# A change to a kernel

A Trainium2 kernel in raw Bass. Each change is traced through the code before it is run; then its result is given, and at the end why.

## The inputs

From the reference program:

~~~python
D_MODEL = 1024
BATCH = 1
SEQ = 512
DEPTH = 2
N_META = 16
BLOCK = 128
HEAD_DIM = 64
RWKV_WIDTH = D_MODEL // 2
FOX_WIDTH = D_MODEL - RWKV_WIDTH
RWKV_HEADS = RWKV_WIDTH // HEAD_DIM
FOX_HEADS = FOX_WIDTH // HEAD_DIM
D_FF = 2816
LORA_DECAY = 64
LORA_A = 64
LORA_V = 32
LORA_G = 160
NORM_EPS = 1e-6
LNX_EPS = 64e-5
NEG_INF = -1e30
N_RWKV_COLS = 3 * RWKV_WIDTH + LORA_DECAY + LORA_A + LORA_G
N_FOX_COLS = 3 * FOX_WIDTH + FOX_HEADS
N_COLS = N_RWKV_COLS + N_FOX_COLS
kernel_name = 'hybrid_rwkv7_fox_macaron_trunk'
_drawn_inputs = setup_inputs
def setup_inputs(seed: int = 0) -> dict:
    key = jax.random.key(seed)
    ks = jax.random.split(key, 24)
    f32 = jnp.float32
    def nrm(k, shape, scale):
        return jax.random.normal(k, shape, f32) * scale
    def unif(k, shape, lo, hi):
        return jax.random.uniform(k, shape, f32, lo, hi)
    dm1 = DEPTH - 1
    return {
        'x': nrm(ks[0], (BATCH, SEQ, D_MODEL), 1.0),
        'meta_tokens': nrm(ks[1], (N_META, D_MODEL), 1.0),
        'norm_gains': 1.0 + nrm(ks[2], (DEPTH, 6, D_MODEL), 0.02),
        'ffn_w_in': nrm(ks[3], (DEPTH, 2, D_MODEL, 2 * D_FF), D_MODEL ** -0.5),
        'ffn_w_out': nrm(ks[4], (DEPTH, 2, D_FF, D_MODEL), D_FF ** -0.5),
        'w_in': nrm(ks[5], (DEPTH, D_MODEL, N_COLS), D_MODEL ** -0.5),
        'w_in_vres': nrm(ks[6], (dm1, D_MODEL, LORA_V), D_MODEL ** -0.5),
        'shift_mu': unif(ks[7], (DEPTH, N_RWKV_COLS), 0.0, 1.0),
        'shift_mu_vres': unif(ks[8], (dm1, LORA_V), 0.0, 1.0),
        'decay_up': nrm(ks[9], (DEPTH, LORA_DECAY, RWKV_WIDTH), 0.1),
        'decay_bias': unif(ks[10], (DEPTH, RWKV_WIDTH), -6.0, -1.0),
        'iclr_up': nrm(ks[11], (DEPTH, LORA_A, RWKV_WIDTH), 0.5 * LORA_A ** -0.5),
        'iclr_bias': nrm(ks[12], (DEPTH, RWKV_WIDTH), 0.1),
        'gate_up': nrm(ks[13], (DEPTH, LORA_G, RWKV_WIDTH), LORA_G ** -0.5),
        'vres_up': nrm(ks[14], (dm1, LORA_V, RWKV_WIDTH), 0.5 * LORA_V ** -0.5),
        'vres_bias': 1.0 + nrm(ks[15], (dm1, RWKV_WIDTH), 0.1),
        'k_k': 0.85 + nrm(ks[16], (DEPTH, RWKV_WIDTH), 0.02),
        'k_a': 1.0 + nrm(ks[17], (DEPTH, RWKV_WIDTH), 0.02),
        'r_k': nrm(ks[18], (DEPTH, RWKV_HEADS, HEAD_DIM), 0.1),
        'ln_x_w': 1.0 + nrm(ks[19], (DEPTH, RWKV_WIDTH), 0.02),
        'ln_x_b': nrm(ks[20], (DEPTH, RWKV_WIDTH), 0.02),
        'forget_bias': unif(ks[21], (DEPTH, FOX_HEADS), 1.0, 6.0),
        'fox_out_gain': 1.0 + nrm(ks[22], (DEPTH, FOX_WIDTH), 0.02),
        'w_out': nrm(ks[23], (DEPTH, D_MODEL, D_MODEL), D_MODEL ** -0.5),
    }
def setup_inputs(seed=0):
    import zlib
    import numpy as np
    out = dict(_drawn_inputs(seed))
    spreads = {}
    factors = {'shift_mu_vres': 29.776,
     'iclr_bias': 3.054,
     'vres_bias': 142.48,
     'k_k': 29.22,
     'k_a': 5.579,
     'ln_x_w': 27.061,
     'ln_x_b': 59.755,
     'fox_out_gain': 12.986,
     'w_in_vres': 8.0,
     'vres_up': 8.0}
    for name, (base, spread) in spreads.items():
        noise = np.random.default_rng([zlib.crc32(name.encode()), seed]).standard_normal(out[name].shape)
        drawn = base * np.exp(spread * noise) if base else spread * noise
        out[name] = __import__('jax').numpy.asarray(drawn.astype(out[name].dtype))
    for name, factor in factors.items():
        out[name] = (out[name] * factor).astype(out[name].dtype)
    return out
~~~

## The kernel

This version passes the check below. Parts that the changes do not touch are left out, as marked.

~~~python
from contextlib import ExitStack
import numpy as np
import concourse.bass as bass
from concourse import mybir
D_MODEL = 1024
SEQ = 512
N_META = 16
DEPTH = 2
D_FF = 2816
HEAD = 64
WIDTH = 512
P = 128
T = SEQ + N_META
HT = T // 2
DT = D_MODEL // P
WT = WIDTH // P
# ... lines 17 to 20 left out
LAST = T - (N_CHUNK - 1) * CHUNK
QT = [0, 107, 214, 321, 428, 528]
NQ = len(QT) - 1
HEADS = WIDTH // HEAD
NORM_EPS = 1e-6
# ... lines 26 to 31 stand in the diff
FFN_UNITS = 2 * (FH + DT)
PROJ_UNITS = 14
WO_UNITS = DT // 2
LAYER_UNITS = 2 * FFN_UNITS + PROJ_UNITS + WO_UNITS
QF, KF, VF, R, K, V, WA, GD, MISC = 0, 4, 8, 12, 16, 20, 24, 25, 26
N_TILES = 27
FORGET_ROW = 64
GAIN, MU = 0, 6 * DT
DBIAS = MU + N_TILES - R
IBIAS, VBIAS, KKG, KAG, RKG, LNW, LNB, FOXG = (DBIAS + WT * n for n in range(1, 9))
FBIAS = FOXG + WT
N_PAR = FBIAS + 1
LEVELS = 6
IDENT, ONES, HEADSUM, CAUSAL, PAIRMASK = 0, 128, 256, 384, 512
LEVEL = PAIRMASK + 256
RESET = LEVEL + LEVELS * P
N_CONST = RESET + T
# ... lines 49 to 53 left out
def build(nc, h_in, ffn_in, ffn_out, proj, w_out, lora, params, consts, out):
    ctx = ExitStack()
    with ctx:
        def sb(name, shape, dt=F32):
            return ctx.enter_context(nc.sbuf_tensor(name, shape, dt))
        def sem(name):
            return ctx.enter_context(nc.semaphore(name))
        h = sb("h", [P, DT, T])
        raw = sb("raw", [P, 2, UNIT])
        v_first = sb("v_first", [P, WT, T])
        cst = sb("cst", [P, N_CONST])
        prm = sb("prm", [P, DEPTH * N_PAR])
        root = sb("root", [P, T])
        rs_pre = sb("rs_pre", [P, T])
        rs_post = sb("rs_post", [P, T])
# ... lines 69 to 73 left out
        with ExitStack() as low:
            def lo_sb(name, shape, dt=F32):
                return low.enter_context(nc.sbuf_tensor(name, shape, dt))
# ... lines 77 to 80 left out
            c_tok = lo_sb("c_tok", [P, NQ, HEADS])
# ... lines 82 to 93 left out
        with ExitStack() as f:
            def ff_sb(name, shape, dt=F32):
                return f.enter_context(nc.sbuf_tensor(name, shape, dt))
# ... lines 97 to 104 left out
        aa = sb("aa", [P, WT, T])
        ll = sb("ll", [P, WT, T])
        kk = sb("kk", [P, WT, T])
        bonus = sb("bonus", [P, WT, T])
        ps = ctx.enter_context(nc.psum_tensor("ps", [P, 8, 512], F32))
        def spread(ap, n):
            return ap.unsqueeze(1).broadcast_to([ap.shape[0], n, ap.shape[1]])
        def tile(i, n=1):
            return tiles[:, i * T:(i + n) * T]
        def group(i, c0=0, c1=T, p0=0, p1=P):
            return tiles[p0:p1, i * T:(i + WT) * T].rearrange("p (m t) -> p m t", m=WT)[:, :, c0:c1]
# ... lines 116 to 128 stand in the diff
        e_fwd = [e_all[:, q, 0:WT * (CHUNK + 1)].rearrange("p (m t) -> p m t", m=WT) for q in range(2)]
        e_bwd = [e_all[:, q, WT * (CHUNK + 1):].rearrange("p (m t) -> p m t", m=WT) for q in range(2)]
        shifted = [ll[:, 0:3, :].rearrange("p m t -> p (m t)")[:, q * 532:q * 532 + T + 1] for q in range(2)]
        delta = [kk[:, q, :] for q in range(2)]
        def par(l, col, p0=0, p1=P):
            return prm[p0:p1, l * N_PAR + col:l * N_PAR + col + 1]
        ident = cst[:, IDENT:IDENT + P]
        ones = cst[:, ONES:ONES + P]
        headsum = cst[:, HEADSUM:HEADSUM + P]
        ident4 = spread(ident, WT)
        def pair(b):
            return ps[:, b:b + 2, 0:HT]
        def halves(ap):
            return ap.rearrange("p (a t) -> p a t", a=2)
# ... lines 143 to 150 left out
        w_split = sem("w_split")
        unit_done = sem("unit_done")
        evacuated = sem("evacuated")
# ... lines 154 to 170 left out
        tiles_ready = sem("tiles_ready")
        dve_step = sem("dve_step")
        act_step = sem("act_step")
        shift_zero = sem("shift_zero")
        fg_exp = sem("fg_exp")
        fg_abs = sem("fg_abs")
        c_ready = sem("c_ready")
        c_turned = sem("c_turned")
        c_tok_ready = sem("c_tok_ready")
# ... lines 180 to 195 left out
        lora_in = sem("lora_in")
        ksq_ready = sem("ksq_ready")
        decay_done = sem("decay_done")
        iclr_done = sem("iclr_done")
        vres_done = sem("vres_done")
        knorm_done = sem("knorm_done")
        decay_sig = sem("decay_sig")
# ... lines 203 to 209 stand in the diff
        bd_zero = sem("bd_zero")
        e_ready = sem("e_ready")
        ar_built = sem("ar_built")
        bkv_built = sem("bkv_built")
# ... lines 214 to 248 left out
        v_mixed = sem("v_mixed")
# ... lines 250 to 254 left out
        def unit_base(l, phase):
            return l * LAYER_UNITS + {"a": 0, "proj": FFN_UNITS, "wo": FFN_UNITS + PROJ_UNITS,
                                      "b": FFN_UNITS + PROJ_UNITS + WO_UNITS}[phase]
# ... lines 258 to 315 left out
        def _(pe):
# ... lines 317 to 347 left out
            def start_unit(u, base):
                pe.wait_ge(w_split, u + (base + 1))
                wait(pe, evacuated, u + (base - 1))
            def both(bank, w, x, first=True, last=True):
                for half in range(2):
                    ins = product(ps[:, bank + half, 0:HT], w, x[:, half * HT:(half + 1) * HT], first, last)
                return ins
            def statistics(l, n, units_before):
                s = 6 * l + n
                wait(pe, evacuated, units_before)
# ... lines 358 to 360 left out
                both(norm_bank(l, n), ones, sqb[:, (DT - 1) % 2, :], False, True).then_inc(stat_done, 1)
# ... lines 362 to 387 left out
            def projection(l):
                base = unit_base(l, "proj")
                def unit(k, i):
# ... lines 391 to 396 left out
                        statistics(l, 2, base)
                    for m, ins in enumerate(products):
                        if k == 1 and m == 0:
                            pe.wait_ge(root_ready, 6 * l + 3)
# ... lines 401 to 407 stand in the diff
                    ins = pe.transpose(ps[0:n, 4 + j // 4, (j % 4) * P:(j % 4 + 1) * P], c_all[:, QT[j]:QT[j + 1]], ident)
                ins.then_inc(c_turned, 1)
                pe.wait_ge(c_tok_ready, l + 1)
            def attend(l, pr, n_piece):
                pairs = pr + l * WT
                step = pairs * (2 * NQ)
                def scores(s):
                    j, a = divmod(s, 2)
                    nk = QT[j + 1]
# ... lines 417 to 420 left out
                    else:
                        pe.wait_ge(score_read, step + (s if wide else s - 1))
# ... lines 423 to 426 left out
                def turn(s):
                    j, a = divmod(s, 2)
                    n = QT[j + 1] - QT[j]
                    pe.wait_ge(diag_ready, step + (s + 1))
                    if s == 0:
                        pe.wait_ge(vz_ready, pairs + 1)
                    else:
                        pe.wait_ge(prob_t_ready, step + s)
# ... lines 435 to 438 left out
                def values(s):
                    j, a = divmod(s, 2)
                    n = QT[j + 1] - QT[j]
                    pe.wait_ge(prob_t_ready, step + (s + 1))
                    if a == 0 and j:
                        pe.wait_ge(att_read, pairs * NQ + j)
# ... lines 445 to 450 left out
                if n_piece in (1, 3):
# ... lines 452 to 455 left out
                    both(4, ones, c_one[:, a, :]).then_inc(c_spread, 1)
                elif n_piece == 2:
                    pe.wait_ge(v_copied, pairs + 1)
                    for j in range(NQ):
                        n = QT[j + 1] - QT[j]
                        ins = pe.transpose(ps[0:n, 6 + j // 4, (j % 4) * P:(j % 4 + 1) * P], v_pair[:, QT[j]:QT[j + 1]], ident)
# ... lines 462 to 464 left out
                elif n_piece > 4:
                    s, kind = step_piece(n_piece)
                    if kind == 0 and s + 1 < 2 * NQ:
                        scores(s + 1)
                    elif kind == 1:
                        turn(s)
# ... lines 471 to 476 stand in the diff
                    n = WT * l + m
                    todo = [(WA, decay_done, decay_sig, n), (WA, iclr_done, iclr_sig, n), (MISC, vres_done, vres_sig, n - WT)]
                    for i, (src, done, read, count) in enumerate(todo[:3 if l else 2]):
                        if m:
                            pe.wait_ge(read, count)
                        both(2 * i, lora_w[:, i * WIDTH + m * P:i * WIDTH + (m + 1) * P], tile(src)).then_inc(done, 1)
                    pe.wait_ge(ksq_ready, n + 1)
# ... lines 484 to 496 stand in the diff
                if l:
                    pe.wait_ge(vres_sig, WT * l)
                pe.wait_ge(bd_zero, 2 * (l + 1))
                def chunk(c, b, n, beside):
# ... lines 501 to 504 left out
                    for pr in range(WT):
                        if pr >= 2:
                            pe.wait_ge(gram_ready, cc * WT + (pr - 1))
                        for i in range(2):
                            ins = product(ps[:, pr % 2, i * 256:(i + 1) * 256], bkv[:, b, pr, i * P:(i + 1) * P], ar[:, b, pr, :])
# ... lines 510 to 573 left out
            def head_outputs(l):
# ... lines 575 to 586 left out
                def variance(m):
# ... lines 588 to 590 left out
                    both(2 * (m % 2), headsum, aa[:, m, :]).then_inc(var_done, 1)
                def gate(m):
# ... lines 593 to 596 left out
                    both(b, gate_w[:, WIDTH + m * P:WIDTH + (m + 1) * P], tile(MISC), False, True).then_inc(g_done, 1)
# ... lines 598 to 634 left out
                units(pe, WO_UNITS, unit)
                statistics(l, 3, base + WO_UNITS - 1)
                pe.wait_ge(root_ready, 6 * l + 4)
            pe.wait_ge(cst_loaded, 16)
# ... lines 639 to 645 stand in the diff
                mixer_out(l)
                ffn(l, "b", 2 * l + 1, 4 * l + 3, 4)
        @block.scalar
        def _(act):
            eps_pre, eps_half, eps_lnx, one = (eps[:, n:n + 1] for n in range(4))
            def copy(dst, src):
                return act.activation(dst, src, ACT.Copy)
            def split_hi(cols, base, k, i=0):
# ... lines 654 to 656 left out
                copy(w_hi[:, slot(base, k), 0:cols], raw[:, slot(base, k), 0:cols]).then_inc(hi_ready, 1)
            def square(s, k, i, ap):
                if k == 0:
                    wait(act, stat_done, s)
                    act.activation(acc[:, :], ap, ACT.Square).then_inc(sq_ready, 1)
                else:
                    wait(act, acc_added, i * 2 + ((DT - 2) * s + max(k - 2, 0)))
                    act.activation(sqb[:, k % 2, :], ap, ACT.Square).then_inc(sq_ready, 1)
            def load_ln(n):
                act.activation(warm[:, n:n + 1], one, ACT.Ln)
            def inverse_root(l, n, scale, bias):
                count = 6 * l + n + 1
                act.wait_ge(stat_done, count)
                act.activation(halves(root[:, :]), pair(norm_bank(l, n)), ACT.Ln, bias=bias, scale=scale).then_inc(root_ready, 1)
                act.wait_ge(root_ready, count)
                act.activation((rs_pre, rs_post)[n % 2][:, :], root[:, :], ACT.Exp, scale=-0.5).then_inc(rs_ready, 1)
            def prepare(l, g, n, units_before):
                wait(act, unit_done, units_before)
                for m in range(DT):
# ... lines 676 to 679 left out
                    act.activation(x_hi[:, m, :], h[:, m, :], ACT.Copy, scale=par(l, GAIN + n * DT + m)).then_inc(x_hi_ready, 1)
                    square(6 * l + n, m, 0, h[:, m, :])
            def ffn(l, which, f, n):
                for fh in range(2):
                    base = unit_base(l, which) + fh * (FH + DT)
                    def unit_in(k, i):
# ... lines 686 to 695 left out
                        copy(hid_hi[:, u, :], hid[:, q, :]).then_inc(hid_hi_ready, 1)
                    def unit_out(k, i):
# ... lines 698 to 702 left out
                        if fh == 1:
                            act.wait_ge(evacuated, u + (base + FH + 1))
# ... lines 705 to 712 left out
            def projection(l):
                base = unit_base(l, "proj")
                def unit(k, i):
                    if 0 < k < PROJ_UNITS - 1:
                        split_hi(UNIT // 2 if k == PROJ_UNITS - 2 else UNIT, base, k + 1, i)
# ... lines 718 to 735 stand in the diff
                def exponent(s):
                    j, a = divmod(s, 2)
                    n = QT[j + 1] - QT[j]
                    act.wait_ge(max_ready, step + (s + 1))
                    if s >= 2:
                        act.wait_ge(prob_turned, step + (s - 1))
                    act.activation(prob[0:n, a, 0:QT[j + 1]], score[0:n, a, 0:QT[j + 1]], ACT.Exp,
                                   bias=neg_max[0:n, a:a + 1], accum_out=row_sum[0:n, a:a + 1]).then_inc(prob_ready, 1)
                def by_key(s):
                    j, a = divmod(s, 2)
                    n = QT[j + 1] - QT[j]
                    act.wait_ge(prob_turned, step + (s + 1))
                    if j:
                        act.wait_ge(att_done, pairs * NQ + j)
# ... lines 750 to 754 left out
                if n_piece == 0:
                    for a in range(2):
                        rows = slice(a * HEAD, (a + 1) * HEAD)
                        act.activation(qz[rows, a, :], tiles[rows, bass.ds((pr + QF) * T, T)], ACT.Copy, scale=HEAD ** -0.5).then_inc(q_ready, 1)
                    copy(v_pair[:, :], tiles[:, bass.ds((pr + VF) * T, T)]).then_inc(v_copied, 1)
                elif n_piece in (1, 3):
                    act.wait_ge(c_spread, pairs * 2 + (n_piece // 2 + 1))
                    copy(halves(c_key[:, n_piece // 2, :]), pair(4)).then_inc(c_key_ready, 1)
                elif n_piece == 2:
                    act.wait_ge(v_turned, pairs + 1)
                    for a in range(2):
                        cols = slice(a * HEAD, (a + 1) * HEAD)
                        copy(vz[0:QT[1], a, 0:4, cols], ps[0:QT[1], 6, :].rearrange("p (j c) -> p j c", j=4)[:, :, cols])
                        ins = copy(vz[0:T - QT[4], a, 4, cols], ps[0:T - QT[4], 7, cols])
# ... lines 769 to 771 left out
                else:
                    s, kind = step_piece(n_piece)
                    if kind == 0 and s + 1 < 2 * NQ:
                        exponent(s + 1)
                    elif kind == 1:
# ... lines 777 to 802 stand in the diff
                act.wait_ge(att_zero, l + 1)
                def prepare_chunk(c, b, n):
                    tokens = bass.ds(c * CHUNK, n)
                    act.activation(e_fwd[b][:, :, 1:n + 1], ll[:, :, tokens], ACT.Exp, scale=-DECAY)
                    act.activation(e_bwd[b][:, :, 0:n], ll[:, :, tokens], ACT.Exp, scale=DECAY).then_inc(e_ready, 1)
                    for a in range(2):
                        ins = copy(bkv[a * HEAD:(a + 1) * HEAD, b, :, 2 * P + a * HEAD:2 * P + a * HEAD + n],
                                   group(V, p0=a * HEAD, p1=(a + 1) * HEAD)[:, :, tokens])
                    ins.then_inc(v_built, 1)
                def copy4(dst, bank):
                    return copy(dst, ps[:, bank, :].rearrange("p (m c) -> p m c", m=WT))
                def chunk(c, b, n, following, beside):
                    cc = c + l * N_CHUNK
                    for pr in range(WT):
                        act.wait_ge(turned, cc * WT + (pr + 1))
                        copy(tok[:, pr, :], ps[:, 2 + pr % 2, 0:3 * P]).then_inc(tok_ready, 1)
# ... lines 819 to 840 left out
                def pair_of_chunks(pr, last):
# ... lines 842 to 844 left out
                    act.wait_ge(att_done, (pr + l * WT) * NQ + NQ)
# ... lines 846 to 848 left out
            def head_outputs(l):
                g, n = 4 * l + 2, WT * l
                def inv_root(dst, bank, bias, read):
                    act.activation(halves(dst), pair(bank), ACT.Ln, bias=bias, scale=1.0 / HEAD).then_inc(read, 1)
                act.wait_ge(mean_done, n + 1)
                for m in range(WT):
                    act.activation(ll[:, m, :], tile(QF + m), ACT.Square).then_inc(fsq_ready, 1)
                for m in range(WT):
                    act.wait_ge(oc_ready, n + m + 1)
                    act.activation(aa[:, m, :], tile(R + m), ACT.Square).then_inc(osq_ready, 1)
# ... lines 859 to 861 left out
                for m in range(WT):
                    act.activation(ll[:, m, :], ll[:, m, :], ACT.Exp, scale=-0.5).then_inc(frs_ready, 1)
                for m in range(WT):
# ... lines 865 to 867 left out
                    act.activation(aa[:, m, :], aa[:, m, :], ACT.Exp, scale=-0.5).then_inc(ors_ready, 1)
# ... lines 869 to 871 left out
            def operands(m, g, n):
                act.wait_ge(f_ready, n + m + 1)
                copy(x_hi[:, m + WT, :], tile(QF + m)).then_inc(x_hi_ready, 1)
                act.wait_ge(o_ready, n + m + 1)
                copy(x_hi[:, m, :], tile(R + m)).then_inc(x_hi_ready, 1)
            def mixer_out(l):
                base = unit_base(l, "wo")
                def unit(k, i):
# ... lines 880 to 883 left out
                    act.wait_ge(evacuated, i * 2 + (base + k + 1))
# ... lines 885 to 893 left out
            act.dma_start(cst[:, :], consts).then_inc(cst_loaded, 16)
            act.wait_ge(small_loaded, 16)
            act.wait_ge(eps_set, 4)
            split_hi(UNIT, 0, 0)
            split_hi(UNIT, 0, 1)
            for l in range(DEPTH):
                prepare(l, 0, 0, unit_base(l, "a"))
# ... lines 901 to 907 stand in the diff
                split_hi(UNIT, unit_base(l, "wo"), 0)
                head_outputs(l)
                mixer_out(l)
                prepare(l, 3, 4, unit_base(l, "b"))
                ffn(l, "b", 2 * l + 1, 4)
        @block.vector
        def _(dve):
            links = [0]
            def link(ins):
# ... lines 917 to 922 stand in the diff
                dve.tensor_tensor(w_lo[:, q, 0:cols], raw[:, q, 0:cols], w_hi[:, q, 0:cols], ALU.subtract).then_inc(w_split, 1)
            def x_lo_of(l, g, n, m):
                dve.wait_ge(x_hi_ready, DT * (4 * l + g) + m + 1)
                dve.scalar_tensor_tensor(x_lo[:, m, :], h[:, m, :], par(l, GAIN + n * DT + m), x_hi[:, m, :],
                                         ALU.mult, ALU.subtract).then_inc(x_lo_ready, 1)
            def update(l, post, y, following):
                by_pool, own = len(POOL_TILES) * (3 * l + post), (DT - len(POOL_TILES)) * (3 * l + post)
                dve.wait_ge(rs_ready, 6 * l + 2 * post + 2)
                def scale(m):
                    dve.tensor_tensor(y[:, m, :], y[:, m, :], rs_post[:, :], ALU.mult).then_inc(y_scaled_dve, 1)
                todo = [m for m in range(DT) if m not in POOL_TILES]
                scale(todo[0])
                for m in range(DT):
# ... lines 936 to 943 left out
                    dve.scalar_tensor_tensor(h[:, m, :], y[:, m, :], par(l, GAIN + (2 * post + 1) * DT + m), h[:, m, :],
                                             ALU.mult, ALU.add).then_inc(h_ready, 1)
# ... lines 946 to 948 left out
            def ffn(l, which, f, n):
                for fh in range(2):
                    base = unit_base(l, which) + fh * (FH + DT)
                    def unit_in(k, i):
# ... lines 953 to 961 left out
                        dve.tensor_tensor(halves(gs[:, q, :]), pair(4 * q), halves(rs_pre[:, :]), ALU.mult).then_inc(gs_ready, 1)
                        dve.wait_ge(unit_done, u + (base + 1))
                        dve.tensor_tensor(halves(us[:, q, :]), pair(4 * q + 2), halves(rs_pre[:, :]), ALU.mult).then_inc(evacuated, 1)
                        dve.wait_ge(hid_hi_ready, e)
                        dve.tensor_tensor(hid_lo[:, u, :], hid[:, q, :], hid_hi[:, u, :], ALU.subtract).then_inc(hid_lo_ready, 1)
                    def unit_out(k, i):
# ... lines 968 to 973 left out
                        if fh == 0:
                            dve.tensor_copy(halves(y_ffn[:, u, :]), pair(4 * q)).then_inc(evacuated, 1)
                        else:
                            dve.tensor_tensor(halves(y_ffn[:, u, :]), pair(4 * q), halves(y_ffn[:, u, :]), ALU.add).then_inc(evacuated, 1)
# ... lines 978 to 981 left out
            def projection(l):
# ... lines 983 to 986 left out
                def heads_unit(k, i):
# ... lines 988 to 994 left out
                    ins.then_inc(evacuated, 1)
                def shifted_unit(k, i):
# ... lines 997 to 1000 left out
                    wait(dve, tiles_ready, i * 4 + (15 * l + 2 * k - R))
                    for j in range(1 if single else 2):
                        ins = dve.tensor_tensor(halves(shifted[j][:, 1:T + 1]), pair(4 * slot(base, k) + 2 * j), halves(rs_pre[:, :]), ALU.mult)
                    ins.then_inc(evacuated, 1)
                    for j in range(1 if single else 2):
                        number = 2 * k + j - R
                        dve.wait_ge(delta_ready, i * 4 + (15 * l + number + 1))
                        if isinstance(i, int):
                            dst, mu = tile(R + number), par(l, MU + number)
                        else:
                            dst = tiles[:, bass.ds((i * 4 + (R + number)) * T, T)]
                            mu = prm[:, bass.ds(i * 4 + (l * N_PAR + MU + number), 1)]
                        dve.scalar_tensor_tensor(dst, delta[j], mu, shifted[j][:, 1:T + 1], ALU.mult, ALU.add).then_inc(tiles_ready, 1)
                for j in range(2):
# ... lines 1015 to 1030 stand in the diff
                def soft(s):
                    j, a = divmod(s, 2)
                    nk = QT[j + 1]
                    n = nk - QT[j]
                    dve.wait_ge(scored, step + (s + 1))
                    c_query = c_tok[0:n, j, bass.ds(pr * 2 + a, 1)]
                    if nk <= 512:
                        dve.scalar_tensor_tensor(score[0:n, a, 0:nk], ps[0:n, 4 + a, 0:nk], c_query, c_key[0:n, a, 0:nk],
                                                 ALU.add, ALU.add).then_inc(score_read, 1)
                    else:
                        dve.scalar_tensor_tensor(halves(score[0:n, a, :]), ps[0:n, 4:6, 0:HT], c_query, halves(c_key[0:n, a, :]),
                                                 ALU.add, ALU.add).then_inc(score_read, 1)
                    dve.wait_ge(score_read, step + (s + 1))
                    own = score[0:n, a, QT[j]:nk]
                    dve.tensor_tensor(own, own, cst[0:n, CAUSAL:CAUSAL + n], ALU.add).then_inc(masked, 1)
                    dve.wait_ge(masked, step + (s + 1))
                    dve.tensor_reduce(neg_max[0:n, a:a + 1], score[0:n, a, 0:nk], AX.X, ALU.max, negate=True).then_inc(max_ready, 1)
                def scale(s):
                    j, a = divmod(s, 2)
                    n = QT[j + 1] - QT[j]
                    dve.wait_ge(prob_ready, step + (s + 1))
                    dve.reciprocal(inv_sum[0:n, a:a + 1], row_sum[0:n, a:a + 1]).then_inc(inv_ready, 1)
                    dve.wait_ge(inv_ready, step + (s + 1))
                    if s >= 2:
                        dve.wait_ge(prob_turned, step + (s - 1))
                    dve.tensor_scalar(diag[0:n, a, 0:n], cst[0:n, IDENT:IDENT + n], inv_sum[0:n, a:a + 1], None, ALU.mult).then_inc(diag_ready, 1)
                if n_piece == 0:
                    for a in range(2):
                        dve.tensor_scalar(c_one[:, a, :], c_all[:, :], cst[:, bass.ds(pr * 2 + (IDENT + FORGET_ROW + a), 1)], -1.0,
                                          ALU.mult, ALU.mult).then_inc(c_one_ready, 1)
                elif n_piece == 4:
                    soft(0)
                elif n_piece > 4:
                    s, kind = step_piece(n_piece)
                    j, a = divmod(s, 2)
                    if kind == 0:
                        scale(s)
                        if s + 1 < 2 * NQ:
                            soft(s + 1)
                    elif kind == 2 and a == 1:
                        n = QT[j + 1] - QT[j]
# ... lines 1072 to 1105 stand in the diff
                    dve.memset(e_fwd[b][:, :, 0:1], 1.0)
                dve.memset(hs, 0.0)
                dve.memset(ar[:, :, :, :], 0.0).then_inc(bd_zero, 1)
                dve.wait_ge(bd_zero, 2 * (l + 1))
                def build_ar(c, b, n, cc):
                    tokens = bass.ds(c * CHUNK, n)
                    dve.wait_ge(e_ready, cc + 1)
                    for a in range(2):
                        rows = slice(a * HEAD, (a + 1) * HEAD)
                        dve.scalar_tensor_tensor(ar[rows, b, :, a * HEAD:a * HEAD + n], kk[rows, :, tokens], -1.0, e_fwd[b][rows, :, 0:n], ALU.mult, ALU.mult)
                        ins = dve.tensor_tensor(ar[rows, b, :, P + a * HEAD:P + a * HEAD + n],
                                                group(R, p0=a * HEAD, p1=(a + 1) * HEAD)[:, :, tokens], e_fwd[b][rows, :, 1:n + 1], ALU.mult)
# ... lines 1118 to 1120 left out
                def chunk(c, b, n, following, beside):
                    cc = c + l * N_CHUNK
                    for pr in range(WT):
                        dve.wait_ge(gram_done, cc * WT + (pr + 1))
                        dve.tensor_tensor(gm[:, pr, :].rearrange("p (i c) -> p i c", i=2), ps[:, pr % 2, :].rearrange("p (i c) -> p i c", i=2),
                                          spread(cst[:, PAIRMASK:PAIRMASK + 256], 2), ALU.mult).then_inc(gram_ready, 1)
                    beside(0)
                    dve.wait_ge(off_ready, cc * LEVELS + 1)
                    dve.tensor_tensor(ym, uo, ident4, ALU.add).then_inc(y_ready, 1)
                    dve.wait_ge(z0_done, cc + 1)
                    dve.tensor_tensor(zm, bank4(0), ident4, ALU.add).then_inc(z_ready, 1)
                    beside(1)
                    for v in range(1, LEVELS):
                        beside(2 * v)
                        if v < LEVELS - 1:
                            dve.wait_ge(zd_done, cc * 4 + v)
                            dve.tensor_tensor(zm, bank4(2), zm, ALU.add).then_inc(z_ready, 1)
                        dve.wait_ge(yd_done, cc * 5 + v)
                        dve.tensor_tensor(ym, bank4(3), ym, ALU.add).then_inc(y_ready, 1)
# ... lines 1140 to 1145 left out
                    dve.tensor_tensor(hs, bank4(3), hs, ALU.add).then_inc(h_added, 1)
                    dve.wait_ge(h_added, cc + 1)
                    dve.tensor_tensor(hs, hs, e_fwd[b][:, :, n:n + 1].broadcast_to([P, WT, P]), ALU.mult).then_inc(state_ready, 1)
                    beside(14)
                def pair_of_chunks(pr, last):
# ... lines 1151 to 1153 left out
                    dve.wait_ge(prob_turned, (pr + l * WT) * (2 * NQ) + 2 * NQ)
# ... lines 1155 to 1157 left out
            def head_outputs(l):
                g, n = 4 * l + 2, WT * l
                def lows(m):
                    for i, (src, k) in enumerate(((tile(QF + m), m + WT), (tile(R + m), m))):
                        dve.wait_ge(x_hi_ready, DT * g + 2 * m + i + 1)
                        dve.tensor_tensor(x_lo[:, k, :], src, x_hi[:, k, :], ALU.subtract).then_inc(x_lo_ready, 1)
                for m in range(WT):
                    dve.wait_ge(mean_done, n + m + 1)
                    dve.scalar_tensor_tensor(halves(tile(R + m)), pair(2 * (m % 2)), -1.0 / HEAD, halves(tile(R + m)), ALU.mult, ALU.add).then_inc(oc_ready, 1)
                for m in range(WT):
                    o, of = tile(R + m), tile(QF + m)
                    dve.wait_ge(frs_ready, n + m + 1)
                    dve.scalar_tensor_tensor(of, of, par(l, FOXG + m), ll[:, m, :], ALU.mult, ALU.mult).then_inc(f_ready, 1)
# ... lines 1171 to 1175 left out
                    dve.tensor_tensor(halves(o), halves(o), pair(4 + 2 * (m % 2)), ALU.mult).then_inc(o_ready, 1)
# ... lines 1177 to 1179 left out
            def mixer_out(l):
                base = unit_base(l, "wo")
                for k in range(WO_UNITS):
# ... lines 1183 to 1187 left out
                    ins.then_inc(evacuated, 1)
# ... lines 1189 to 1197 left out
                dve.wait_ge(h_loaded[m], 16)
                x_lo_of(0, 0, 0, m)
            dve.wait_ge(cst_loaded, 16)
            for l in range(DEPTH):
# ... lines 1202 to 1208 stand in the diff
                head_outputs(l)
                mixer_out(l)
                update(l, 1, y_mix, (l, 3, 4))
                ffn(l, "b", 2 * l + 1, 4)
                update(l, 2, y_ffn, (l + 1, 0, 0) if l + 1 < DEPTH else None)
        @block.gpsimd
        def _(pool):
            def add_squares(s, k, i=0):
# ... lines 1217 to 1221 left out
                pool.tensor_tensor(acc[:, :], acc[:, :], sqb[:, k % 2, :], ALU.add).then_inc(acc_added, 1)
            def ffn(l, which, f, n):
                for m in range(DT):
                    add_squares(6 * l + n, m)
                for fh in range(2):
                    base = unit_base(l, which) + fh * (FH + DT)
                    def unit_in(k, i):
                        u, q = i * 2 + k, slot(base, k)
                        pool.wait_ge(sg_ready, u + (FH * (2 * f + fh) + 1))
                        pool.wait_ge(evacuated, u + (base + 1))
                        pool.tensor_tensor(hid[:, q, :], sg[:, q, :], us[:, q, :], ALU.mult).then_inc(hid_ready, 1)
# ... lines 1233 to 1235 left out
            def scale_y(l, post, y):
                pool.wait_ge(rs_ready, 6 * l + 2 * post + 2)
                for m in POOL_TILES:
                    pool.tensor_tensor(y[:, m, :], y[:, m, :], rs_post[:, :], ALU.mult).then_inc(y_scaled, 1)
            def projection(l):
                for m in range(DT):
                    add_squares(6 * l + 2, m)
                base = unit_base(l, "proj")
                def unit(k, i):
                    pool.wait_ge(evacuated, i * 2 + (base + k + 1))
# ... lines 1246 to 1254 stand in the diff
                    pool.wait_ge(e_ready, cc + 1)
                    for a in range(2):
                        rows = slice(a * HEAD, (a + 1) * HEAD)
                        for i, src in enumerate((aa[rows, :, :], group(K, p0=a * HEAD, p1=(a + 1) * HEAD))):
                            pool.tensor_tensor(bkv[rows, b, :, i * P + a * HEAD:i * P + a * HEAD + n], src[:, :, tokens],
                                               e_bwd[b][rows, :, 0:n], ALU.mult).then_inc(bkv_built, 1)
                            pool.wait_ge(bkv_built, cc * 4 + (2 * a + i + 1))
                def chunk(c, b, n, following):
                    cc = c + l * N_CHUNK
                    pool.wait_ge(gram_ready, cc * WT + WT)
                    for v in range(LEVELS):
# ... lines 1266 to 1270 left out
                        pool.tensor_tensor(uo, gm[:, :, 0:P], spread(cst[:, LEVEL + v * P:LEVEL + (v + 1) * P], WT), ALU.mult).then_inc(off_ready, 1)
# ... lines 1272 to 1280 left out
            for l in range(DEPTH):
# ... lines 1282 to 1284 left out
                pool.wait_ge(evacuated, unit_base(l, "wo"))
                pool.wait_ge(tiles_ready, 15 * (l + 1))
# ... lines 1287 to 1310 left out
def lay_out(x, meta_tokens, norm_gains, ffn_w_in, ffn_w_out, w_in, w_in_vres, shift_mu, shift_mu_vres,
# ... lines 1312 to 1332 left out
    wo = w_out.reshape(DEPTH, DT, P, WO_UNITS, 2, P).transpose(0, 3, 2, 4, 1, 5).reshape(DEPTH, WO_UNITS, P, UNIT)
# ... lines 1334 to 1364 left out
~~~

## The check

Each version is built for the chip and then run in the instruction-level simulator with its race detector on. The run must end, and the outputs must be finite and agree with the reference within bounds. A version can fail by a data race, a semaphore race, a deadlock, NaN or inf, wrong values, a read of memory that it has not written, or a refusal by the build. The simulator fills memory that was never written with NaN and refuses most reads of bytes that still belong to an earlier tile.

## Change 1, to the kernel above

~~~diff
--- before.py
+++ after.py
@@ -26,6 +26,7 @@
 LNX_EPS = 64e-5
 DECAY = float(np.exp(-0.5))
 NEG = -1e30
+BONUS_BANKS = (0, 2, 6, 4)
 POOL_TILES = (0, 2, 4)
 UNIT = 16 * P
 OUT_UNIT = FH * P
@@ -116,13 +117,15 @@
         ym, zm, qm, uo, rb, sa, hs = (work[:, n, :, :] for n in range(7))
         lora_w = gm[:, :, :].rearrange("p m c -> p (m c)")[:, 0:3 * WIDTH]
         spare = work[:, :, :, :].rearrange("p n m c -> p (n m c)")
-        tmp = [spare[:, n * T:(n + 1) * T] for n in range(3)]
-        k_square = [spare[:, n * T:(n + 1) * T] for n in (3, 4)]
+        v_weight = [spare[:, n * T:(n + 1) * T] for n in range(WT)]
+        k_inverse = [root[:, :], rs_post[:, :]] + [spare[:, n * T:(n + 1) * T] for n in (4, 5)]
         gate_w = tiles[:, KF * T:KF * T + 2 * WIDTH]
         y_mix = tiles[:, KF * T:(KF + DT) * T].rearrange("p (m t) -> p m t", m=DT)
         slots = raw[:, :, :].rearrange("p q c -> p (q c)")
         prob, c_one, c_key = (slots[:, 2 * n * T:2 * (n + 1) * T].rearrange("p (a t) -> p a t", a=2) for n in range(3))
         v_pair = slots[:, 6 * T:7 * T]
+        k_square = [prob[:, q, :] for q in range(2)]
+        v_mix = [c_one[:, q, :] for q in range(2)]
         score = sqb
         c_all = acc
         fg = score
@@ -203,7 +206,9 @@
         iclr_sig = sem("iclr_sig")
         vres_sig = sem("vres_sig")
         kmax_ready = sem("kmax_ready")
-        kroot_ready = sem("kroot_ready")
+        kln_ready = sem("kln_ready")
+        kinv_ready = sem("kinv_ready")
+        v_step = sem("v_step")
         rk_ready = sem("rk_ready")
         bonus_done = sem("bonus_done")
         bonus_ready = sem("bonus_ready")
@@ -401,7 +406,8 @@
                     ins.then_inc(unit_done, 1)
                 units(pe, PROJ_UNITS, unit)
             def forget_gates(l):
-                pe.wait_ge(evacuated, unit_base(l, "wo"))
+                if l:
+                    pe.wait_ge(vres_sig, WT * l)
                 pe.wait_ge(c_ready, l + 1)
                 for j in range(NQ):
                     n = QT[j + 1] - QT[j]
@@ -471,6 +477,7 @@
                     elif kind == 2:
                         values(s)
             def low_rank(l):
+                pe.wait_ge(evacuated, unit_base(l, "wo"))
                 pe.wait_ge(lora_loaded, 16 * (l + 1))
                 pe.wait_ge(lora_in, 3 * (l + 1))
                 for m in range(WT):
@@ -484,13 +491,14 @@
                     if m:
                         pe.wait_ge(kmax_ready, n)
                     both(6, headsum, k_square[m % 2]).then_inc(knorm_done, 1)
+                pe.wait_ge(decay_sig, WT * (l + 1))
                 pe.wait_ge(iclr_sig, WT * (l + 1))
-                for m in range(WT):
-                    n = WT * l + m
-                    pe.wait_ge(rk_ready, n + 1)
-                    if m >= 2:
-                        pe.wait_ge(bonus_ready, n - 1)
-                    both(2 * (m % 2), headsum, bonus[:, m, :]).then_inc(bonus_done, 1)
+                pe.wait_ge(kmax_ready, WT * (l + 1))
+                for m in range(WT):
+                    if m == WT - 1:
+                        forget_gates(l)
+                    pe.wait_ge(rk_ready, WT * l + m + 1)
+                    both(BONUS_BANKS[m], headsum, bonus[:, m, :]).then_inc(bonus_done, 1)
             def chunks(l):
                 pe.wait_ge(bonus_ready, WT * (l + 1))
                 pe.wait_ge(kmax_ready, WT * (l + 1))
@@ -639,7 +647,6 @@
             for l in range(DEPTH):
                 ffn(l, "a", 2 * l, 4 * l, 0)
                 projection(l)
-                forget_gates(l)
                 low_rank(l)
                 chunks(l)
                 head_outputs(l)
@@ -718,18 +725,6 @@
                     if k == 0:
                         inverse_root(l, 2, 1.0 / D_MODEL, eps_pre)
                 units(act, PROJ_UNITS, unit)
-            def forget_gates(l):
-                row = slice(FORGET_ROW, FORGET_ROW + HEADS)
-                act.wait_ge(fg_abs, l + 1)
-                act.activation(fg[row, 1, :], fg[row, 1, :], ACT.Exp).then_inc(act_step, 1)
-                act.wait_ge(act_step, l + 1)
-                act.activation(fg[row, 1, :], fg[row, 1, :], ACT.Ln, bias=one[row, :]).then_inc(fg_exp, 1)
-                act.wait_ge(c_turned, l + 1)
-                for j in range(NQ):
-                    n = QT[j + 1] - QT[j]
-                    c0 = (j % 4) * P + FORGET_ROW
-                    ins = copy(c_tok[0:n, j, :], ps[0:n, 4 + j // 4, c0:c0 + HEADS])
-                ins.then_inc(c_tok_ready, 1)
             def attend(l, pr, n_piece):
                 pairs = pr + l * WT
                 step = pairs * (2 * NQ)
@@ -777,26 +772,47 @@
                         by_key(s)
             def low_rank(l):
                 act.wait_ge(evacuated, unit_base(l, "wo"))
+                act.wait_ge(w_split, unit_base(l, "wo"))
                 act.wait_ge(tiles_ready, 15 * (l + 1))
+                def square_k(m):
+                    if m >= 2:
+                        act.wait_ge(knorm_done, WT * l + m - 1)
+                    act.activation(k_square[m % 2], tile(K + m), ACT.Square, scale=par(l, KKG + m)).then_inc(ksq_ready, 1)
+                act.activation(tile(GD), tile(GD), ACT.Sigmoid).then_inc(lora_in, 1)
                 act.activation(tile(WA)[0:64, :], tile(WA)[0:64, :], ACT.Tanh).then_inc(lora_in, 1)
-                act.activation(tile(GD), tile(GD), ACT.Sigmoid).then_inc(lora_in, 1)
                 act.activation(tile(MISC)[0:32, :], tile(MISC)[0:32, :], ACT.Sigmoid).then_inc(lora_in, 1)
+                square_k(0)
+                square_k(1)
                 for m in range(WT):
                     n = WT * l + m
-                    if m >= 2:
-                        act.wait_ge(knorm_done, n - 1)
-                    act.activation(k_square[m % 2], tile(K + m), ACT.Square, scale=par(l, KKG + m)).then_inc(ksq_ready, 1)
                     act.wait_ge(decay_done, n + 1)
                     act.activation(halves(ll[:, m, :]), pair(0), ACT.Sigmoid, bias=par(l, DBIAS + m)).then_inc(decay_sig, 1)
                     act.wait_ge(iclr_done, n + 1)
                     act.activation(halves(aa[:, m, :]), pair(2), ACT.Sigmoid, bias=par(l, IBIAS + m)).then_inc(iclr_sig, 1)
-                    act.wait_ge(kmax_ready, n + 1)
-                    act.activation(root[:, :], tmp[1], ACT.Sqrt).then_inc(kroot_ready, 1)
                     if l:
                         act.wait_ge(vres_done, n - WT + 1)
-                        if m:
-                            act.wait_ge(v_mixed, n - WT)
-                        act.activation(halves(tmp[0]), pair(4), ACT.Sigmoid, bias=par(l, VBIAS + m)).then_inc(vres_sig, 1)
+                        act.activation(halves(v_weight[m]), pair(4), ACT.Sigmoid, bias=par(l, VBIAS + m)).then_inc(vres_sig, 1)
+                    else:
+                        act.activation(v_first[:, m, :], tile(V + m), ACT.Copy)
+                    if m < 2:
+                        square_k(m + 2)
+                row = slice(FORGET_ROW, FORGET_ROW + HEADS)
+                act.wait_ge(fg_abs, l + 1)
+                act.activation(fg[row, 1, :], fg[row, 1, :], ACT.Exp).then_inc(act_step, 1)
+                act.wait_ge(act_step, l + 1)
+                act.activation(fg[row, 1, :], fg[row, 1, :], ACT.Ln, bias=one[row, :]).then_inc(fg_exp, 1)
+                for m in range(WT):
+                    act.wait_ge(kmax_ready, WT * l + m + 1)
+                    act.activation(k_inverse[m], k_inverse[m], ACT.Ln).then_inc(kln_ready, 1)
+                for m in range(WT):
+                    act.wait_ge(kln_ready, WT * l + m + 1)
+                    act.activation(k_inverse[m], k_inverse[m], ACT.Exp, scale=-0.5).then_inc(kinv_ready, 1)
+                act.wait_ge(c_turned, l + 1)
+                for j in range(NQ):
+                    n = QT[j + 1] - QT[j]
+                    c0 = (j % 4) * P + FORGET_ROW
+                    ins = copy(c_tok[0:n, j, :], ps[0:n, 4 + j // 4, c0:c0 + HEADS])
+                ins.then_inc(c_tok_ready, 1)
             def chunks(l):
                 act.wait_ge(bonus_ready, WT * (l + 1))
                 act.wait_ge(bd_zero, 2 * (l + 1))
@@ -901,7 +917,6 @@
                 ffn(l, "a", 2 * l, 0)
                 prepare(l, 1, 2, unit_base(l, "proj"))
                 projection(l)
-                forget_gates(l)
                 low_rank(l)
                 chunks(l)
                 act.wait_ge(mean_done, WT * l + 1)
@@ -917,6 +932,10 @@
                 links[0] += 1
                 ins.then_inc(dve_step, 1)
                 dve.wait_ge(dve_step, links[0])
+            def step(ins):
+                links[0] += 1
+                ins.then_inc(dve_step, 1)
+                return links[0]
             def split_lo(cols, base, k, i=0):
                 q = slot(base, k)
                 dve.wait_ge(hi_ready, i * 2 + (base + k + 1))
@@ -1015,16 +1034,6 @@
                     link(dve.memset(shifted[j][:, 0:1], 0.0))
                 units(dve, R // 2, heads_unit)
                 units(dve, PROJ_UNITS - R // 2, shifted_unit, R // 2)
-            def forget_gates(l):
-                row = slice(FORGET_ROW, FORGET_ROW + HEADS)
-                link(dve.memset(c_all[:, :], 0.0))
-                dve.wait_ge(tiles_ready, 15 * (l + 1))
-                link(dve.tensor_scalar(fg[row, 0, :], tile(MISC)[row, :], par(l, FBIAS, FORGET_ROW, FORGET_ROW + HEADS), None, ALU.add))
-                dve.scalar_tensor_tensor(fg[row, 1, :], fg[row, 0, :], -1.0, fg[row, 0, :], ALU.mult, ALU.min).then_inc(fg_abs, 1)
-                dve.wait_ge(fg_exp, l + 1)
-                link(dve.scalar_tensor_tensor(fg[row, 0, :], fg[row, 0, :], 0.0, fg[row, 1, :], ALU.min, ALU.subtract))
-                dve.tensor_tensor_scan(c_all[row, :], cst[row, ONES:ONES + 1].broadcast_to([HEADS, T]), fg[row, 0, :], 0.0,
-                                       ALU.mult, ALU.add).then_inc(c_ready, 1)
             def attend(l, pr, n_piece):
                 pairs = pr + l * WT
                 step = pairs * (2 * NQ)
@@ -1072,34 +1081,43 @@
                         dve.wait_ge(att_done, pairs * NQ + (j + 1))
                         dve.tensor_copy(tiles[:, bass.ds((pr + QF) * T + QT[j], n)], ps[:, 7, 0:n]).then_inc(att_read, 1)
             def low_rank(l):
+                row = slice(FORGET_ROW, FORGET_ROW + HEADS)
+                link(dve.memset(c_all[:, :], 0.0))
+                dve.wait_ge(tiles_ready, 15 * (l + 1))
+                link(dve.tensor_scalar(fg[row, 0, :], tile(MISC)[row, :], par(l, FBIAS, FORGET_ROW, FORGET_ROW + HEADS), None, ALU.add))
+                dve.scalar_tensor_tensor(fg[row, 1, :], fg[row, 0, :], -1.0, fg[row, 0, :], ALU.mult, ALU.min).then_inc(fg_abs, 1)
                 for m in range(WT):
                     n = WT * l + m
+                    k, b = tile(K + m), bonus[:, m, :]
                     dve.wait_ge(decay_sig, n + 1)
-                    link(dve.tensor_tensor_scan(ll[:, m, :], cst[:, RESET:RESET + T], ll[:, m, :], 0.0, ALU.mult, ALU.add))
-                    link(dve.tensor_scalar(kk[:, m, :], tile(K + m), par(l, KKG + m), None, ALU.mult))
+                    step(dve.tensor_tensor_scan(ll[:, m, :], cst[:, RESET:RESET + T], ll[:, m, :], 0.0, ALU.mult, ALU.add))
+                    kk_scaled = step(dve.tensor_scalar(kk[:, m, :], k, par(l, KKG + m), None, ALU.mult))
+                    dve.wait_ge(iclr_sig, n + 1)
+                    a_scaled = step(dve.tensor_scalar(b, aa[:, m, :], 1.0, par(l, KAG + m), ALU.subtract, ALU.mult))
                     dve.wait_ge(knorm_done, n + 1)
-                    dve.tensor_scalar(halves(tmp[1]), pair(6), 1e-24, None, ALU.max).then_inc(kmax_ready, 1)
-                    dve.wait_ge(kroot_ready, n + 1)
-                    link(dve.reciprocal(tmp[2], root[:, :]))
-                    link(dve.tensor_tensor(kk[:, m, :], kk[:, m, :], tmp[2], ALU.mult))
-                    dve.wait_ge(iclr_sig, n + 1)
-                    link(dve.tensor_scalar(tmp[2], aa[:, m, :], 1.0, par(l, KAG + m), ALU.subtract, ALU.mult))
-                    dve.wait_ge(ksq_ready, n + 1)
-                    link(dve.scalar_tensor_tensor(tile(K + m), tmp[2], 1.0, tile(K + m), ALU.add, ALU.mult))
-                    link(dve.tensor_tensor(aa[:, m, :], kk[:, m, :], aa[:, m, :], ALU.mult))
-                    if l == 0:
-                        link(dve.tensor_copy(v_first[:, m, :], tile(V + m)))
-                    else:
-                        dve.wait_ge(vres_sig, n - WT + 1)
-                        link(dve.tensor_tensor(tmp[2], v_first[:, m, :], tile(V + m), ALU.subtract))
-                        dve.tensor_tensor(tmp[2], tmp[2], tmp[0], ALU.mult).then_inc(v_mixed, 1)
-                        dve.wait_ge(v_mixed, n - WT + 1)
-                        link(dve.tensor_tensor(tile(V + m), tile(V + m), tmp[2], ALU.add))
-                    dve.scalar_tensor_tensor(bonus[:, m, :], tile(R + m), par(l, RKG + m), tile(K + m), ALU.mult, ALU.mult).then_inc(rk_ready, 1)
+                    dve.tensor_scalar(halves(k_inverse[m]), pair(6), 1e-24, None, ALU.max).then_inc(kmax_ready, 1)
+                    dve.wait_ge(dve_step, max(kk_scaled, a_scaled))
+                    link(dve.scalar_tensor_tensor(k, b, 1.0, k, ALU.add, ALU.mult))
+                    dve.scalar_tensor_tensor(b, tile(R + m), par(l, RKG + m), k, ALU.mult, ALU.mult).then_inc(rk_ready, 1)
+                dve.wait_ge(fg_exp, l + 1)
+                link(dve.scalar_tensor_tensor(fg[row, 0, :], fg[row, 0, :], 0.0, fg[row, 1, :], ALU.min, ALU.subtract))
+                dve.tensor_tensor_scan(c_all[row, :], cst[row, ONES:ONES + 1].broadcast_to([HEADS, T]), fg[row, 0, :], 0.0,
+                                       ALU.mult, ALU.add).then_inc(c_ready, 1)
+                normed = []
+                for m in range(WT):
+                    dve.wait_ge(kinv_ready, WT * l + m + 1)
+                    normed.append(step(dve.tensor_tensor(kk[:, m, :], kk[:, m, :], k_inverse[m], ALU.mult)))
+                    if m:
+                        dve.wait_ge(dve_step, normed[m - 1])
+                        step(dve.tensor_tensor(aa[:, m - 1, :], kk[:, m - 1, :], aa[:, m - 1, :], ALU.mult))
+                dve.wait_ge(dve_step, normed[-1])
+                link(dve.tensor_tensor(aa[:, WT - 1, :], kk[:, WT - 1, :], aa[:, WT - 1, :], ALU.mult))
                 for m in range(WT):
                     n = WT * l + m
                     dve.wait_ge(bonus_done, n + 1)
-                    dve.tensor_tensor(halves(bonus[:, m, :]), pair(2 * (m % 2)), halves(tile(V + m)), ALU.mult).then_inc(bonus_ready, 1)
+                    if l:
+                        dve.wait_ge(v_mixed, n - WT + 1)
+                    dve.tensor_tensor(halves(bonus[:, m, :]), pair(BONUS_BANKS[m]), halves(tile(V + m)), ALU.mult).then_inc(bonus_ready, 1)
                 dve.wait_ge(bonus_ready, WT * (l + 1))
             def chunks(l):
                 for b in range(2):
@@ -1202,7 +1220,6 @@
                 ffn(l, "a", 2 * l, 0)
                 update(l, 0, y_ffn, (l, 1, 2))
                 projection(l)
-                forget_gates(l)
                 low_rank(l)
                 chunks(l)
                 split_lo(UNIT, unit_base(l, "wo"), 0)
@@ -1246,9 +1263,23 @@
                     for j in range(1 if k == PROJ_UNITS - 1 else 2):
                         pool.tensor_tensor(delta[j], shifted[j][:, 0:T], shifted[j][:, 1:T + 1], ALU.subtract).then_inc(delta_ready, 1)
                 units(pool, PROJ_UNITS - R // 2, unit, R // 2)
+            def mix_values(l):
+                for m in range(WT):
+                    n = WT * (l - 1) + m
+                    v, mix = tile(V + m), v_mix[m % 2]
+                    if m >= 2:
+                        pool.wait_ge(v_mixed, n - 1)
+                    pool.tensor_tensor(mix, v_first[:, m, :], v, ALU.subtract).then_inc(v_step, 1)
+                    pool.wait_ge(v_step, 2 * n + 1)
+                    pool.wait_ge(vres_sig, n + 1)
+                    pool.tensor_tensor(mix, mix, v_weight[m], ALU.mult).then_inc(v_step, 1)
+                    pool.wait_ge(v_step, 2 * n + 2)
+                    pool.tensor_tensor(v, v, mix, ALU.add).then_inc(v_mixed, 1)
             def chunks(l):
                 pool.memset(bkv[:, :, :, :], 0.0).then_inc(bd_zero, 1)
                 pool.wait_ge(bd_zero, 2 * (l + 1))
+                if l:
+                    mix_values(l)
                 pool.wait_ge(bonus_ready, WT * (l + 1))
                 def build_bk(c, b, n, cc):
                     tokens = bass.ds(c * CHUNK, n)
~~~

### Trace

1. Diff inventory, in order.
- `BONUS_BANKS = (0, 2, 6, 4)`: PSUM bank pairs for the bonus products.
- Views: `tmp` becomes `v_weight` (4 × T in `work`). `k_inverse` is `root`, `rs_post` and two T spans of `work`. `k_square` moves to `prob`, and `v_mix` to `c_one` (both in `raw`).
- Semaphores: `kroot_ready` goes; `kln_ready`, `kinv_ready` and `v_step` come.
- PE: `forget_gates` is called inside `low_rank` before bonus m = 3; waits are rearranged.
- ACT: forget gates merged in; Sqrt replaced by Ln and Exp; the `v_first` copy for l = 0 is added.
- DVE: forget gates merged; `step` helper; value mixing removed; bonus waits on `v_mixed`.
- Pool: new `mix_values`, called in `chunks` for l = 1 after the `bd_zero` wait.

2. Space in `work`. The seven [WT, P] planes hold 7·512 = 3584 floats per partition. `k_inverse[3]` is 5·528 to 6·528 = 2640..3168, so it fits. `v_weight` covers 0..2112, disjoint from 2112..3168. `hs` is 3072..3584 and overlaps `k_inverse[3]`. `dve.memset(hs, 0.0)` comes after `dve.wait_ge(dve_step, normed[-1])`, which follows the last read of `k_inverse[3]`. This closes.

3. Is `raw` free when `k_square` is written? ACT now does `act.wait_ge(w_split, unit_base(l, "wo"))`. Each `w_split` increment follows the subtraction that reads `raw`, so all projection units have been read. The load of the next unit is in lines left out, so its gate is not judged.

4. `root` and `rs_post` as scratch. `root` was last read by the Exp of `inverse_root(l, 2)`, on ACT. DVE writes it after `knorm_done`, whose chain passes through later ACT increments (`ksq_ready`). `rs_post` was last read by `update(l, 0)` and Pool's `scale_y`. Next ACT runs Ln in place after `kmax_ready`, Exp after `kln_ready`, and DVE reads after `kinv_ready`. Every hand-over has a wait.

5. PSUM banks, layer 0. The low-rank products use banks 0-1 and 2-3 (4-5 only when l = 1), and knorm uses 6-7. Before the bonus loop PE waits for `decay_sig`, `iclr_sig` and `kmax_ready` at 4(l+1), so banks 0-3 and 6-7 have been read. `forget_gates` transposes into banks 4 and 5; for l = 1 it first waits for `vres_sig` 4. It ends on `c_tok_ready`, after ACT has read 4 and 5. Only then does bonus m = 3 write 4-5. No bank conflict.

6. Cycle check on layer 0.
- m = 0: ACT issues `square_k(0)` and `square_k(1)` first, so PE's `ksq_ready` 1 is met and `knorm_done` reaches 1. `square_k(2)` then waits for `knorm_done` 1.
- m = 1: PE waits for `kmax_ready` 1, which DVE gives after `decay_sig` 1, `iclr_sig` 1 and `knorm_done` 1. All are available.
- m = 3: no further squares; `knorm_done` reaches 4.
- ACT then meets `fg_abs` 1 (DVE issued it before its loop) and gives `fg_exp`. DVE gives `c_ready` 1, PE passes `forget_gates`, ACT copies `c_tok`, and PE issues bonus m = 3.
- DVE's bonus loop has `if l:` around the `v_mixed` wait, so it is skipped. Layer 0 ends `low_rank`.

7. Same-engine hazards on DVE. `dve.wait_ge(dve_step, max(kk_scaled, a_scaled))` precedes `scalar_tensor_tensor(k, b, 1.0, k, ...)`, so `b` is written. `link` there finishes the read of `b` before `rk` overwrites it. Overwriting `tile(K + m)` follows `knorm_done` n+1, which follows ACT's square of the old K. The vector page of the Trainium skill says a DRAIN does not make a same-engine read-after-write safe; here each such pair has a semaphore wait, and the last `link` covers earlier `step`s of the in-order engine.

8. `v_first` for l = 0: `act.activation(v_first[:, m, :], tile(V + m), ACT.Copy)` carries no increment. Its reader is Pool in layer 1. Later ACT instructions with increments lie between, and the Trainium skill states ScalarE's queue is strict FIFO. The write is a whole layer earlier; nothing printed makes this pair fail.

9. Operands. Pool's three `tensor_tensor` in `mix_values` take SBUF operands only, so the PSUM ban does not apply. DVE reads one PSUM input in `halves(k_inverse[m])` and in the bonus product. These are legal.

10. Layer 1: who increments `v_mixed`? The old DVE increment is removed; the only printed one is `pool.tensor_tensor(v, v, mix, ALU.add).then_inc(v_mixed, 1)` in `mix_values`. The DVE bonus loop waits: `dve.wait_ge(v_mixed, n - WT + 1)`, for l = 1, m = 0, n = 4, a value of 1. What does Pool need before that? In Pool's `chunks(1)` the order is `memset(bkv).then_inc(bd_zero, 1)`, then `pool.wait_ge(bd_zero, 2 * (l + 1))` = 4, then `mix_values(1)`.

11. Who raises `bd_zero`? Pool's `memset(bkv)` adds 1 per layer, and DVE's `dve.memset(ar[:, :, :, :], 0.0).then_inc(bd_zero, 1)` adds 1 per layer. After layer 0 it is 2, which meets the waits for 2(l+1) = 2. In layer 1 Pool's own memset makes it 3. The fourth increment is in DVE's `chunks(1)`, which the main loop calls after `low_rank(1)`.

12. Can DVE reach it? DVE in `low_rank(1)` stands at the bonus loop, m = 0, on `v_mixed` ≥ 1. `v_mixed` is 0, since layer 0 never increments it. Pool is held at `bd_zero` ≥ 4 with value 3. DVE waits for Pool and Pool for DVE; each queue is in order, so neither passes its wait.

13. Could an unseen line supply the fourth count? All printed waiters (PE, DVE, Pool, ACT) use 2(l+1), matching exactly the two printed increments per layer; an extra increment would let those waits pass before both memsets finished. The two printed increments therefore account for the whole threshold. The old code had no such cycle: DVE did its own mixing, so its `low_rank` needed nothing from Pool's `chunks`.

14. Do other engines loosen it? PE in `low_rank(1)` can finish all four bonus products, then waits in `chunks` for `bonus_ready` 8, which comes from DVE after `v_mixed`. ACT waits for the same value in its `chunks`. All four stop.

15. Forecast. Layer 0 traces clean in steps 2 to 9. In layer 1 the cycle `v_mixed` → Pool's `bd_zero` wait → DVE's `memset(ar)` → DVE's `v_mixed` wait holds on every schedule. The version should stop there as a deadlock, with no printed race met earlier.

Verdict before the run: it deadlocks (chance of passing: 3 in 100).

### Result

The version deadlocked.

~~~text
DeadlockException: Deadlock detected!
simulate(): machine quiescent with 7 timeline(s) still parked — deadlock:
  Core 0: DVE waits for PL, PL waits for DVE.
  The program has branches, so an instruction said to be still to come may never run.
  Core 0: DVE is stuck at I-17866 (TensorTensor, kernel.py:1120): v_mixed (Sem216) is 0 and must be >= 1. PL I-19698 (TensorTensor, kernel.py:1277) would add 1, but comes 3 instructions after I-19693, where PL is stuck; 3 more instructions would add to it.
  Core 0: PL is stuck at I-19693 (TensorTensor, kernel.py:1272): bd_zero (Sem177) is 3 and must be >= 4. DVE I-17880 (Memset, kernel.py:1126) would add 1, but comes 10 instructions after I-17866, where DVE is stuck.
  Core 0: SP is stuck at I-610 (DMACopy, kernel.py:314): att_read (Sem160) is 20 and must be >= 40. DVE I-18052 (TensorCopy, kernel.py:1082) would add 1, but comes 76 instructions after I-17866, where DVE is stuck; 9 more instructions would add to it.
  Core 0: ACT is stuck at I-14721 (EventSemaphore, just before kernel.py:822): bonus_ready (Sem176) is 4 and must be >= 8. DVE I-17866 (TensorTensor, kernel.py:1120) would add 1, but DVE is stuck at it; 3 more instructions would add to it.
  Core 0: PE is stuck at I-9450 (EventSemaphore, just after kernel.py:323): bonus_ready (Sem176) is 4 and must be >= 8. DVE I-17866 (TensorTensor, kernel.py:1120) would add 1, but DVE is stuck at it; 3 more instructions would add to it.
~~~

## Trying a fix

Steps 10 to 12 found this cycle: DVE waits for `v_mixed` (0, must be >= 1), while PL is stuck on `bd_zero` (3, must be >= 4) before `mix_values(1)`. A repair must start mixing before that wait; it needs nothing from DVE's `memset(ar)`.

~~~diff
--- before.py
+++ after.py
@@ -1278,7 +1278,7 @@
             def chunks(l):
                 pool.memset(bkv[:, :, :, :], 0.0).then_inc(bd_zero, 1)
-                pool.wait_ge(bd_zero, 2 * (l + 1))
                 if l:
                     mix_values(l)
+                pool.wait_ge(bd_zero, 2 * (l + 1))
                 pool.wait_ge(bonus_ready, WT * (l + 1))
                 def build_bk(c, b, n, cc):
~~~

Pool can now raise `v_mixed` to 4 after `vres_sig`, so DVE finishes its bonus products and reaches the fourth `bd_zero` increment. No count changes. The mixing now starts earlier, but `evacuated` and `tiles_ready` already order it after the last uses of `raw` and the writes of V, and `v_weight` stays clear of `k_inverse`. Layer 1 beyond the old stop has not yet run, so a hidden race or wrong value remains the main risk. Chance of passing: 86 in 100.

The patched version passed the check.

The run confirms that with `mix_values(l)` ahead of the `bd_zero` wait both layers end with values within bounds; the patched version was not run on a chip. This cures the fault and gives up nothing of the change: the value mixing stays on Pool, and the wait still stands before `build_bk`. The forecast's "must" is too strict: a repair needs only that no wait ahead of the mixing depends on what DVE does after its `v_mixed` wait, and moving the call is one way to get that. The forecast's claim that `evacuated` and `tiles_ready` order the uses of `raw` likely holds, but rests partly on left-out lines.

## Why change 1 failed

The deciding rule is that a wait blocks all later work on its in-order queue; it comes from the message and the code. Before the change DVE mixed the values itself, so its `low_rank` needed nothing from Pool's `chunks` and the same Pool wait was harmless. A chip would hang too: the Trainium skill's page on debugging hangs names unsatisfiable semaphore waits as a cause.

The trace in hindsight. Steps 10 to 12 decided it, and the message confirms them. Step 13 excluded an unseen fourth increment by the matching thresholds, and the message lists only the DVE memset as the missing one.

The parking of PE and ACT in step 14 is confirmed; the message adds SP, stuck on `att_read`. Steps 3 and 4 rested in part on left-out lines: the load that next fills `raw`, and the waits around `scale_y`. Those accesses, and the unsignalled `v_first` copy of step 8, also stand in the patched version, so the checker raised no objection to them; their behaviour on a chip was not run.

To carry over. When work moves to another engine's queue, list every wait that stands ahead of it there and ask whether any is met only by an instruction that, directly or through the waits of other engines, comes after the consumer's wait for that work. Trace each layer that takes the `if l:` branch, since the first layer can skip the cycle.
